# A change to a kernel

A Trainium2 kernel in raw Bass. Each change is traced through the code before it is run; then its result is given, and at the end why.

## The inputs

From the reference program:

~~~python
D_MODEL = 1024
BATCH = 1
SEQ = 512
DEPTH = 1
DEC_BATCH = 8
DEC_SEQ = 4
PAST_LEN = 2048
PAGE_SIZE = 128
DN_HEADS = 8
DN_HEAD_DIM = 128
DN_WIDTH = DN_HEADS * DN_HEAD_DIM
CONV_W = 4
DN_CONV_CH = 3 * DN_WIDTH
DN_CHUNK = 64
NSA_HEADS = 16
NSA_KV_HEADS = 2
NSA_GROUP = NSA_HEADS // NSA_KV_HEADS
NSA_HEAD_DIM = 64
NSA_WIDTH = NSA_HEADS * NSA_HEAD_DIM
NSA_KV_WIDTH = NSA_KV_HEADS * NSA_HEAD_DIM
CMP_BLOCK = 32
CMP_STRIDE = 16
CMP_RATIO = CMP_BLOCK // CMP_STRIDE
SLC_BLOCK = 64
N_SELECT = 16
WINDOW = 512
Q_BLOCK = 64
N_EXPERTS = 64
TOP_K = 6
N_GROUPS = 8
TOPK_GROUPS = 4
D_EXPERT = 256
D_SHARED = 256
ROUTED_SCALE = 2.5
MOE_BLOCK = 128
D_IN_PROJ = 4 * DN_WIDTH + 2 * DN_HEADS + NSA_WIDTH + 6 * NSA_KV_WIDTH + 3 * NSA_HEADS + 2 * D_MODEL
DEEPNORM_ALPHA = (2.0 * DEPTH) ** 0.25
DEEPNORM_BETA = (8.0 * DEPTH) ** -0.25
LN_EPS = 1e-5
RMS_EPS = 1e-6
NEG = -1e30
FORCE_BONUS = 1e6
F32 = jnp.float32
kernel_name = 'hybrid_gdn_nsa_moe_deepnorm_step'
~~~

The reference program's inputs, by name, type and shape:

~~~text
x_prompt: float32 [1, 512, 1024]
x_sample: float32 [8, 4, 1024]
cache_cmp_kv: float32 [1, 160, 128, 2, 2, 64]
cache_slc_kv: float32 [1, 160, 128, 2, 2, 64]
cache_win_kv: float32 [1, 8, 512, 2, 2, 64]
state_delta_S: float32 [1, 8, 8, 128, 128]
state_delta_conv: float32 [1, 8, 3, 3072]
page_table: int32 [8, 16]
w_in: float32 [1, 1024, 8000]
dn_conv_w: float32 [1, 4, 3072]
dn_A_log: float32 [1, 8]
dn_dt_bias: float32 [1, 8]
dn_norm_w: float32 [1, 128]
nsa_cmp_w1: float32 [1, 2, 2048, 64]
nsa_cmp_pos: float32 [1, 2, 32, 64]
nsa_cmp_w2: float32 [1, 2, 64, 64]
w_out: float32 [1, 1024, 1024]
ln1_g: float32 [1, 1024]
ln1_b: float32 [1, 1024]
w_router: float32 [1, 1024, 64]
b_router: float32 [1, 64]
w_exp_gate: float32 [1, 64, 1024, 256]
w_exp_up: float32 [1, 64, 1024, 256]
w_exp_down: float32 [1, 64, 256, 1024]
w_sh_gate: float32 [1, 1024, 256]
w_sh_up: float32 [1, 1024, 256]
w_sh_down: float32 [1, 256, 1024]
ln2_g: float32 [1, 1024]
ln2_b: float32 [1, 1024]
~~~

## The kernel

This version passes the check below. Parts that the changes do not touch are left out, as marked.

~~~python
from contextlib import ExitStack
import numpy as np
import concourse.bass as bass
from concourse import mybir
D = 1024
NP_TOK = 512
NB, NT = 8, 4
NS_TOK = NB * NT
NTOK = NP_TOK + NS_TOK
PAST, PAGE, NPOOL = 2048, 128, 160
NPG = PAST // PAGE
H, DH = 8, 128
CH = 3 * H * DH
QH, KVH, G, HD = 16, 2, 8, 64
WIN = 512
NE, DE = 64, 256
ALPHA = 2.0 ** 0.25
NEG = -1e30
P = 128
KD = D // P
NTILE = 5
# ... lines 22 to 27 left out
NCMP_P = 31
NCMP_S = 127
NBLK = 33
# ... lines 31 to 36 stand in the diff
COL_QKV, COL_Z, COL_AB, COL_NQ, COL_KV, COL_NG, COL_MG = 0, 3072, 4096, 4112, 5136, 5904, 5952
KVW = COL_MG - COL_KV
SLOPES = [2.0 ** (-(j + 1) / 2.0) for j in range(QH)]
def shape_constants():
# ... lines 41 to 46 left out
    same = (s[:, None] // NT) == (s[None, :] // NT)
# ... lines 48 to 69 left out
    row = np.arange(P)
# ... lines 71 to 73 left out
    key = col // 256 * 256 + col % P * 2 + col // P % 2
# ... lines 75 to 79 left out
    new, rows = [], []
# ... lines 81 to 90 left out
    c["forced"] = np.broadcast_to(np.where((blk == 0) | (blk >= NBLK - 2), 1e6, 0.0), (P, NBLK)).astype(f)
    c["group"] = (row[:, None] // 8 == row[None, :] // 8).astype(f)
# ... lines 93 to 99 stand in the diff
    for br in range(2):
        for j in range(4):
# ... lines 102 to 105 left out
    away = np.broadcast_to(away, (P, 4, QH, 2, 4))
    c["aug_table"] = (-sl[None, None, :, None, None] * away.astype(f)).reshape(P, QH * 32).astype(f)
# ... lines 108 to 114 stand in the diff
    fp32 = mybir.dt.float32
    ALU = mybir.AluOpType
    ACT = mybir.ActivationFunctionType
    AX = mybir.AxisListType
    ctx = ExitStack()
    with ctx:
        def sb(name, shape, dt=fp32):
            return ctx.enter_context(nc.sbuf_tensor(name, shape, dt))
        def sem(name):
            taken.append(nc.alloc_semaphore(name=f"{name}_{stage[0]}"))
            return taken[-1]
# ... lines 126 to 143 left out
        hT = sb("hT", [P, KD, NTOK])
        kvt = sb("kvt", [P, NTILE, KVW])
        ident = sb("ident", [P, P])
        ones = sb("ones", [P, P])
        tri = sb("tri", [P, P])
# ... lines 149 to 156 left out
        psum = ctx.enter_context(nc.psum_tensor("bank", [P, 8 * 512], fp32))
        banks = [psum[:, i * 512:(i + 1) * 512] for i in range(8)]
# ... lines 159 to 171 left out
        b.at = ARENA - RING * D
        wh = [b(KD, P) for _ in range(RING)]
        b.at = 0
# ... lines 175 to 204 left out
        S = [b(P), b(P)]
# ... lines 206 to 222 left out
        q.at = low
# ... lines 224 to 239 left out
        q.at = tail
# ... lines 241 to 246 left out
        q.at = low
# ... lines 248 to 252 left out
        sums = q(4, QH * 2)
# ... lines 254 to 258 left out
        at = q.at
        PTp.append(q(2, 5 * 512))
        assert q.at <= few, (q.at, few)
        q.at = at
# ... lines 263 to 267 left out
        q.at = low
# ... lines 269 to 275 left out
        q.at = few
# ... lines 277 to 284 left out
        q.at = tail
# ... lines 286 to 300 left out
        spare.at = 0
        spare_flat = kvt.rearrange("p t c -> p (t c)")
# ... lines 303 to 345 left out
        d = Carve()
# ... lines 347 to 363 stand in the diff
        gr = [d(NTILE, G, G) for _ in range(2)]
        v8 = d(NTILE, 8)
        cnt = d(NTILE)
# ... lines 367 to 391 stand in the diff
        hb = sb("hb", [P, 2, H])
        page_ids = sb("page_ids", [1, NB * NPG], mybir.dt.int32)
        page_all = sb("page_all", [P, NB * NPG], mybir.dt.int32)
        pair_ids = sb("pair_ids", [P, NGRP], mybir.dt.int32)
        class Steps:
            def __init__(self, eng, own):
                self.eng, self.own, self.n = eng, own, {}
            def __call__(self, ins, signal=None):
# ... lines 400 to 402 left out
                ins.then_inc(s, 1)
                self.eng.wait_ge(s, self.n[k])
# ... lines 405 to 414 left out
        xt_banked = sem("xt_banked")
# ... lines 416 to 455 left out
        y_banked = sem("y_banked")
# ... lines 457 to 471 left out
        o_banked = sem("o_banked")
# ... lines 473 to 476 left out
        h_ready = sem("h_ready")
# ... lines 478 to 482 left out
        def _(sp):
# ... lines 484 to 492 left out
            sp.dma_start(hb[:, 0, :], io["dn_dt_bias"][0:1, :].to_broadcast([P, H])).then_inc(misc_in, 16)
            sp.dma_start(hb[:, 1, :], io["dn_A_log"][0:1, :].to_broadcast([P, H])).then_inc(misc_in, 16)
            sp.wait_ge(kv_ready, 2 * NTILE)
            for n in range(3):
                cols = slice(n * 256, n * 256 + 256)
                dst = io[("out2", "out3", "out4")[n]][0, 0].rearrange("(t p) s h d -> p t (s h d)", p=P)
                sp.dma_start(dst, kvt[:, 0:4, cols]).then_inc(kv_out, 16)
                rows = kvt[0:NS_TOK, 4, cols]
                if n < 2:
                    dst = io[("out7", "out8")[n]][0].rearrange("b t s h d -> (b t) (s h d)")
                    sp.dma_start(dst, rows).then_inc(kv_out, 16)
# ... lines 504 to 1743 left out
        def _(dve):
# ... lines 1745 to 1906 left out
            def job_max(job):
# ... lines 1908 to 1926 left out
                V.tensor_reduce(neg_s[:, b:b + 1], low_s[:, b, 0:nc_ + 1], AX.X, ALU.min).then_inc(sd_max, 1)
            def top_blocks(job):
# ... lines 1929 to 1937 left out
                V.tensor_scalar(kept[:, pair % 2], sel[:, 1], -1e37, -2.0 ** 100, ALU.is_gt, ALU.mult).then_inc(sel_ready, 1)
# ... lines 1939 to 1983 left out
        r_in = sem("r_in")
        sh_in = sem("sh_in")
        o_banked = sem("o_banked")
# ... lines 1987 to 1994 left out
        sc_exp = sem("sc_exp")
# ... lines 1996 to 2001 stand in the diff
        s_ht_banked = sem("s_ht_banked")
# ... lines 2003 to 2008 left out
        def _(sp):
            sp.dma_start(x1[:, 0:4, :], io["x_prompt"][0].rearrange("(t p) d -> p t d", p=P)).then_inc(d_in, 16)
            sp.dma_start(x1[0:NS_TOK, 4, :], io["x_sample"].rearrange("b t d -> (b t) d")).then_inc(d_in, 16)
            for n, name in enumerate(("ln1_g", "ln1_b", "ln2_g", "ln2_b")):
                sp.dma_start(lnw[:, n], io[name].to_broadcast([P, D])).then_inc(d_in, 16)
# ... lines 2014 to 2029 stand in the diff
            for t in range(NTILE):
# ... lines 2031 to 2037 left out
                last.then_inc(o_banked, 1)
            for t in range(NTILE):
                t0, n = tok(t)
                pe.wait_ge(x1_ready, t + 1)
                for half in range(2):
# ... lines 2043 to 2045 left out
                    for k in range(4):
# ... lines 2047 to 2053 stand in the diff
                    last = mm(banks[6][0:n, t * NE:(t + 1) * NE], xT[:, k, t0:t0 + n], wr[:, k], start=(k == 0), stop=(k == KD - 1))
            last.then_inc(lg_banked, 1)
            pe.wait_ge(sh_in, 48)
            for t in range(NTILE):
# ... lines 2058 to 2072 left out
                        last = mm(banks[2 + half][0:n, :], shs[2][:, f * P:f * P + n], shd[:, f, half * 512:half * 512 + 512],
                                  start=(f == 0), stop=(f == 1))
# ... lines 2075 to 2083 stand in the diff
        @block.scalar
        def _(sc):
# ... lines 2086 to 2101 left out
            for t in range(NTILE):
                n = tok(t)[1]
                sc.wait_ge(s_gu_banked, t + 1)
                actv(shs[0][0:n], banks[0][0:n, 0:DE], ACT.Silu).then_inc(s_sg_ready, 1)
# ... lines 2106 to 2111 stand in the diff
            V = nc.vector
            dve.wait_ge(d_in, 16 * 6)
# ... lines 2114 to 2122 left out
            for t in range(NTILE):
                n = tok(t)[1]
                dve.wait_ge(o_banked, t + 1)
                for half in range(2):
                    cs = slice(half * 512, half * 512 + 512)
# ... lines 2128 to 2134 stand in the diff
            step(V.tensor_copy(score[:, 0:4], banks[6][:, 0:4 * NE].rearrange("p (t e) -> p t e", e=NE)))
            step(V.tensor_copy(score[0:NS_TOK, 4], banks[6][0:NS_TOK, 4 * NE:5 * NE]), lg_saved)
# ... lines 2137 to 2155 left out
            wide = gs.rearrange("p t (o i) -> p t o i", o=1).to_broadcast([P, NTILE, G, G])
# ... lines 2157 to 2173 left out
            for n in range(6):
                sh = 1 << n
                step(V.tensor_copy(pre2[:, :, 0:sh], pre[:, :, 0:sh]))
                step(V.tensor_tensor(pre2[:, :, sh:], pre[:, :, sh:], pre[:, :, 0:NE - sh], ALU.add))
                pre, pre2 = pre2, pre
# ... lines 2179 to 2185 stand in the diff
            step(V.tensor_scalar(cnt, cnt, ROUTED_SCALE, None, ALU.mult))
# ... lines 2187 to 2217 stand in the diff
        xt_saved_v = sem("xt_saved_v")
        gu_banked = sem("gu_banked")
        sg_ready = sem("sg_ready")
        h_ready = sem("h_ready")
        ht_banked = sem("ht_banked")
        ht_saved = sem("ht_saved")
        y_banked = sem("y_banked")
        ys_a = sem("ys_a")
# ... lines 2226 to 2387 stand in the diff
        xg_in = sem("xg_in")
        y_out = sem("y_out")
        pool_turns = sem("pool_turns")
        sp_turns = sem("sp_turns")
        dve_turns = sem("dve_turns")
# ... lines 2393 to 2399 stand in the diff
        gu_banked = sem("gu_banked")
        sg_ready = sem("sg_ready")
        h_ready = sem("h_ready")
        ht_banked = sem("ht_banked")
        ht_saved = sem("ht_saved")
        y_banked = sem("y_banked")
# ... lines 2406 to 2409 left out
        def for_each_expert(eng, expert, before=None):
            flag = eng.value_load(over_i[0:1, 0:1])
            with eng.If(flag > 0):
                with eng.Fori(0, PASSES) as r:
                    if before is not None:
                        before(r)
                    with eng.Fori(0, NE) as e:
                        expert(e, r * NE + e + 1)
# ... lines 2418 to 2424 stand in the diff
                sp.wait_ge(y_banked, n)
                sp.sem_inc(sp_turns, 1)
            for_each_expert(sp, expert)
        @block.gpsimd
        def _(pool):
            def expert(e, n):
                pool.wait_ge(list_ready, n)
                pool.sem_inc(pool_turns, 1)
                nc.gpsimd.indirect_dma_start(out=xg[0], out_offset=None, in_=x1_rows,
                                             in_offset=bass.IndirectOffsetOnAxis(ap=rows_i[:, 0, 0:1], axis=0),
                                             bounds_check=NTOK - 1, oob_is_err=False).then_inc(xg_in, 16)
                pool.wait_ge(ys_ready, n)
                pool.sem_inc(pool_turns, 1)
                nc.gpsimd.indirect_dma_start(out=y_rows, out_offset=bass.IndirectOffsetOnAxis(ap=rows_i[:, 0, 1:2], axis=0),
                                             in_=ys[0], in_offset=None,
                                             bounds_check=NTOK * TOP_K - 1, oob_is_err=False).then_inc(y_out, 16)
                pool.wait_ge(y_out, n * 16)
                pool.sem_inc(pool_turns, 1)
            for_each_expert(pool, expert)
        @block.tensor
        def _(pe):
            mm, tr = nc.tensor.matmul, nc.tensor.transpose
# ... lines 2447 to 2453 stand in the diff
                for k in range(KD):
                    last = tr(banks[k // 4][:, k % 4 * P:(k % 4 + 1) * P], xg[0][:, k * P:(k + 1) * P], ident[:, :])
                last.then_inc(xt_banked, 1)
                pe.wait_ge(w_in, n * 48)
                pe.wait_ge(xt_saved, n)
                for k in range(KD):
                    last = mm(banks[2][:, :], xgT[:, k], wgu[0][:, k], start=(k == 0), stop=(k == KD - 1))
                last.then_inc(gu_banked, 1)
                pe.wait_ge(h_ready, n)
                for f in range(2):
                    last = tr(banks[3][:, f * P:(f + 1) * P], hid[:, f * P:(f + 1) * P], ident[:, :])
                last.then_inc(ht_banked, 1)
                pe.wait_ge(ht_saved, n)
                for half in range(2):
                    for f in range(2):
                        last = mm(banks[4 + half][:, :], hidT[:, f], wde[0][:, f, half * 512:half * 512 + 512], start=(f == 0), stop=(f == 1))
                last.then_inc(y_banked, 1)
            for_each_expert(pe, expert)
        @block.scalar
        def _(sc):
            actv = nc.scalar.activation
            def expert(e, n):
                sc.wait_ge(xt_banked, n)
                actv(xgT[:, 0:4], banks[0][:, :].rearrange("p (k n) -> p k n", k=4), ACT.Copy)
                actv(xgT[:, 4:8], banks[1][:, :].rearrange("p (k n) -> p k n", k=4), ACT.Copy).then_inc(xt_saved, 1)
                sc.wait_ge(gu_banked, n)
                actv(sg, banks[2][:, 0:DE], ACT.Silu).then_inc(sg_ready, 1)
                sc.wait_ge(ht_banked, n)
                actv(hidT, banks[3][:, 0:2 * P].rearrange("p (f n) -> p f n", f=2), ACT.Copy).then_inc(ht_saved, 1)
            for_each_expert(sc, expert)
        @block.vector
        def _(dve):
            V = nc.vector
            def next_slots(r):
                V.tensor_scalar(pos, pos, float(-P), None, ALU.add).then_inc(pos_moved, 1)
                dve.wait_ge(pos_moved, r + 1)
                dve.sem_inc(dve_turns, 1)
            def expert(e, n):
# ... lines 2492 to 2509 stand in the diff
        dve_step = sem("dve_step")
# ... lines 2511 to 2520 left out
        def _(sp):
# ... lines 2522 to 2534 left out
        def _(sc):
# ... lines 2536 to 2543 left out
        def _(dve):
# ... lines 2545 to 2576 left out
    arrays, io = {}, {}
# ... lines 2578 to 2581 left out
        io[name] = nc.dram_tensor(f"in_{name}", v.shape, mybir.dt.from_np(v.dtype), kind="ExternalInput").ap()
# ... lines 2583 to 2587 left out
~~~

## The check

Each version is built for the chip and then run in the instruction-level simulator with its race detector on. The run must end, and the outputs must be finite and agree with the reference within bounds. A version can fail by a data race, a semaphore race, a deadlock, NaN or inf, wrong values, a read of memory that it has not written, or a refusal by the build. The simulator fills memory that was never written with NaN and refuses most reads of bytes that still belong to an earlier tile.

## Change 1, to the kernel above

~~~diff
--- before.py
+++ after.py
@@ -31,6 +31,9 @@
 TOP_K = 6
 ROUTED_SCALE = 2.5
 ARENA = 38720
+FIXED = 3
+WIDE = [0, 1, 2] + [7 + 5 * n for n in range(11)]
+FAR = 8192
 RING = 6
 GRING = 20
 NGRP = NB * NPG // 2
@@ -93,7 +96,16 @@
     c["kv_rows"] = np.stack([rh == 0, rh == 1], 1).astype(f)
     gi = np.arange(8)
     t = np.arange(NTILE)[None, :] * P + i[:, None]
-    c["tokens"] = np.stack([t + 1, t * TOP_K], 2).reshape(P, NTILE * 2).astype(f)
+    back = FAR - 2 * t
+    c["tokens"] = np.stack([back // 256 * 256, back % 256, FAR + 2 - 2 * TOP_K * t], 2).reshape(P, NTILE * 3).astype(f)
+    e = np.arange(NE)
+    rank_of = np.zeros(NE)
+    rank_of[WIDE + [n for n in range(NE) if n not in WIDE]] = e
+    first = np.where(e < FIXED, 1e6, 0) - e
+    c["routing"] = np.concatenate([np.broadcast_to(first, (P, NE)), np.broadcast_to(rank_of, (P, NE)), first[i % NE, None],
+                                   i[:, None] % NE], 1).astype(f)
+    c["lists"] = np.concatenate([np.broadcast_to(i, (P, P)), np.broadcast_to(i % 64, (P, P)),
+                                 np.broadcast_to(np.where(np.isin(e, WIDE), P, 64), (P, NE)), FAR + i[:, None] // 64], 1).astype(f)
     c["pair_row"] = (i[:, None] % 64).astype(f)
     sl = np.array(SLOPES, f)
     aug = np.zeros((64, 2, 2, 4, P), f)
@@ -108,7 +120,6 @@
     c["key_slope"] = (i[:, None].astype(f) * sl[None, :]).astype(f)
     upper = np.where(i[:, None] <= i[None, :], 3e38, NEG)
     c["tri_cap"] = np.concatenate([upper, upper], 1).astype(f)
-    c["slots"] = np.broadcast_to(i, (P, P)).astype(f)
     c["before8"] = np.broadcast_to((gi[None, :] < gi[:, None]).reshape(1, 64), (P, 64)).astype(f)
     return c
 def build(nc, io):
@@ -347,17 +358,19 @@
         d.at = KD * NTOK
         x1 = d(NTILE, D)
         lnw = d(4, D)
-        R = d(NTILE, 3, NE)
+        Rb = d(NTILE * 9 * NE // 2).bitcast(bf16).rearrange("p (t c e) -> p t c e", t=NTILE, c=9)
         pos = d(NTILE, NE)
-        slots = d(P)
+        lists = d(2 * P + NE + 1)
+        slots, slots_half, room, far = lists[:, 0:P], lists[:, P:2 * P], lists[:, 2 * P:2 * P + NE], lists[:, 2 * P + NE:]
         bnst = d(2, 6)
         lnst = d(4)
         keep_d = d.at
         wout = [v[:, 0:KD // 2 * D].rearrange("p (k n) -> p k n", n=D) for v in flat]
         wr = d(KD, NE)
         brow = d(NE)
-        tokens = d(NTILE, 2)
+        tokens = d(NTILE, 3)
         before8 = d(G, G)
+        routing = d(2 * NE + 2)
         rt = [d(NTILE, NE) for _ in range(6)]
         m8 = d(NTILE, G, 8)
         gs = d(NTILE, G)
@@ -367,25 +380,38 @@
         shgu = d(KD, 2 * DE)
         shd = d(2, D)
         shs = [d(DE) for _ in range(3)]
-        assert d.at <= ARENA
+        loads_end = d.at
+        d.at = keep_d + 4000
+        d.at = loads_end - 2048 - 3 * DE - 4096
+        mask2 = d(NTILE, 2, NE)
+        maskg = d(NTILE, 2, NE)
+        maskgT = d(NTILE, P)
+        value = d(NTILE, 2, NE)
+        rest = d(NTILE, 2, NE)
+        key = d(NE)
+        perm = d(NE)
+        ranks = d(2)
+        assert d.at <= loads_end - 2048 - 3 * DE
+        d.at = ARENA - 2 * (KD * 2 * DE + 2 * D)
+        assert loads_end <= d.at, (loads_end, d.at)
+        wgu = [d(KD, 2 * DE), d(KD, 2 * DE), hT.rearrange("p k n -> p (k n)")[:, 0:KD * 2 * DE].rearrange("p (k n) -> p k n", k=KD)]
+        wde = [d(2, D), d(2, D), spare_flat[:, 0:2 * D].rearrange("p (k n) -> p k n", k=2)]
         d.at = keep_d
-        wgu = [d(KD, 2 * DE), d(KD, 2 * DE)]
-        wde = [d(2, D), d(2, D)]
-        onehot = [d(NTILE, P), d(NTILE, P)]
+        onehot = [d(NTILE * P // 2).bitcast(bf16).rearrange("p (t s) -> p t s", t=NTILE) for _ in range(2)]
         xg = [d(D), d(D)]
         xgT = d(KD, P)
         sg = d(DE)
         hid = d(DE)
         hidT = d(2, P)
         ys = [d(D), d(D)]
-        lgate = d(4, 1)
-        lempty = d(4, 2)
-        assert d.at <= ARENA
+        vals = d(4, 3)
+        assert d.at <= ARENA - 2 * (KD * 2 * DE + 2 * D)
         d.at = keep_d
         y6 = [d(TOP_K, D), d(TOP_K, D)]
         assert d.at <= ARENA
         rows_i = sb("rows_i", [P, 4, 2], mybir.dt.int32)
         over_i = sb("over_i", [1, 1], mybir.dt.int32)
+        expert_ids = sb("expert_ids", [1, NE], mybir.dt.int32)
         x1_rows = nc.dram_tensor("x1_rows", (NTOK, D), fp32).ap()
         y_rows = nc.dram_tensor("y_rows", (NTOK * TOP_K, D), fp32).ap()
         tk = {n: sb(n, [P, NTILE, H]) for n in ("beta", "gg", "gcum", "bg", "kd", "glast", "hbeta", "tmpa", "tmpb", "tmpc")}
@@ -1996,6 +2022,13 @@
         lg_saved = sem("lg_saved")
         mask_ready = sem("mask_ready")
         pos_banked = sem("pos_banked")
+        maskg_ready = sem("maskg_ready")
+        maskg_banked = sem("maskg_banked")
+        maskg_saved = sem("maskg_saved")
+        cnt_banked = sem("cnt_banked")
+        perm_ready = sem("perm_ready")
+        perm_banked = sem("perm_banked")
+        first_in = sem("first_in")
         s_gu_banked = sem("s_gu_banked")
         s_sg_ready = sem("s_sg_ready")
         s_h_ready = sem("s_h_ready")
@@ -2014,16 +2047,26 @@
             sp.dma_start(wr, io["w_router"][0].rearrange("(k p) n -> p k n", p=P)).then_inc(r_in, 16)
             sp.dma_start(brow, io["b_router"].to_broadcast([P, NE])).then_inc(r_in, 16)
             sp.dma_start(before8, io["before8"].rearrange("p (a b) -> p a b", a=G)).then_inc(r_in, 16)
-            sp.dma_start(tokens, io["tokens"].rearrange("p (t c) -> p t c", c=2)).then_inc(r_in, 16)
-            sp.dma_start(slots, io["slots"]).then_inc(r_in, 16)
+            sp.dma_start(tokens, io["tokens"].rearrange("p (t c) -> p t c", c=3)).then_inc(r_in, 16)
+            sp.dma_start(routing, io["routing"]).then_inc(r_in, 16)
+            sp.dma_start(lists, io["lists"]).then_inc(r_in, 16)
             sp.dma_start(shgu[:, :, 0:DE], io["w_sh_gate"][0].rearrange("(k p) n -> p k n", p=P)).then_inc(sh_in, 16)
             sp.dma_start(shgu[:, :, DE:], io["w_sh_up"][0].rearrange("(k p) n -> p k n", p=P)).then_inc(sh_in, 16)
             sp.dma_start(shd, io["w_sh_down"][0].rearrange("(k p) n -> p k n", p=P)).then_inc(sh_in, 16)
+            def first_weights(i):
+                for n, name in enumerate(("w_exp_gate", "w_exp_up")):
+                    sp.dma_start(wgu[i][:, :, n * DE:(n + 1) * DE], io[name][0, i].rearrange("(k p) n -> p k n", p=P)).then_inc(first_in, 16)
+                sp.dma_start(wde[i], io["w_exp_down"][0, i].rearrange("(k p) n -> p k n", p=P)).then_inc(first_in, 16)
+            first_weights(0)
+            first_weights(1)
             for t in range(NTILE):
                 t0, n = tok(t)
                 sp.wait_ge(x1_ready, t + 1)
                 sp.dma_start(x1_rows[t0:t0 + n], x1[0:n, t]).then_inc(x1_out, 16)
+            sp.wait_ge(o_banked, NTILE)
+            first_weights(2)
             sp.wait_ge(x1_out, 16 * NTILE)
+            sp.wait_ge(first_in, 16 * 9)
         @block.tensor
         def _(pe):
             mm, tr = nc.tensor.matmul, nc.tensor.transpose
@@ -2047,7 +2090,7 @@
                         last = tr(banks[4 + i % 2][:, k * P:k * P + n], x1[0:n, t, (4 * half + k) * P:(4 * half + k + 1) * P], ident[0:n, 0:n])
                     last.then_inc(x1t_banked, 1)
             pe.wait_ge(x1t_ready, 2 * NTILE)
-            pe.wait_ge(r_in, 80)
+            pe.wait_ge(r_in, 96)
             for t in range(NTILE):
                 t0, n = tok(t)
                 for k in range(KD):
@@ -2075,9 +2118,26 @@
                 last.then_inc(s_y_banked, 1)
             pe.wait_ge(mask_ready, 1)
             mask = rt[1]
+            for u in range(NTILE):
+                mm(banks[7][:, 320:384], ones[:, :], mask2[:, u, 0], start=(u == 0), stop=(u == NTILE - 1))
+            for u in range(NTILE):
+                last = mm(banks[7][:, 384:386], mask2[:, u].rearrange("p a e -> p (a e)"), ones[:, 0:2], start=(u == 0), stop=(u == NTILE - 1))
+            last.then_inc(cnt_banked, 1)
+            pe.wait_ge(maskg_ready, 1)
+            for t in range(NTILE):
+                last = tr(banks[4 + t // 4][:, t % 4 * P:t % 4 * P + P], maskg[:, t].rearrange("p a e -> p (a e)"), ident[:, :])
+            last.then_inc(maskg_banked, 1)
+            pe.wait_ge(maskg_saved, 1)
+            pe.wait_ge(perm_ready, 1)
+            for t in range(NTILE):
+                for a_ in range(2):
+                    rows = slice(a_ * 64, a_ * 64 + 64)
+                    mm(banks[2 + t // 4][:, t % 4 * P + a_ * NE:t % 4 * P + a_ * NE + NE], maskgT[rows, t], perm[rows], start=True, stop=True)
+            mm(banks[6][0:1, 320:384], routing[0:64, 2 * NE + 1:2 * NE + 2], perm[0:64], start=True, stop=True).then_inc(perm_banked, 1)
+            pe.wait_ge(mask_ready, 2)
             for t in range(NTILE):
                 for u in range(t + 1):
-                    last = mm(banks[7][:, t * NE:(t + 1) * NE], (tri if u == t else ones)[:, :], mask[:, u], start=(u == 0), stop=(u == t))
+                    mm(banks[7][:, t * NE:(t + 1) * NE], (tri if u == t else ones)[:, :], mask[:, u], start=(u == 0), stop=(u == t))
             for u in range(NTILE):
                 last = mm(banks[7][:, 320:384], ones[:, :], mask[:, u], start=(u == 0), stop=(u == 4))
             last.then_inc(pos_banked, 1)
@@ -2106,6 +2166,9 @@
                 sc.wait_ge(s_ht_banked, t + 1)
                 actv(shs[2].rearrange("p (f n) -> p f n", f=2)[:, :, 0:n], banks[1][:, 0:2 * P].rearrange("p (f n) -> p f n", f=2)[:, :, 0:n],
                      ACT.Copy).then_inc(s_ht_saved, 1)
+            sc.wait_ge(maskg_banked, 1)
+            actv(maskgT[:, 0:4], banks[4].rearrange("p (t n) -> p t n", t=4), ACT.Copy)
+            actv(maskgT[:, 4], banks[5][:, 0:P], ACT.Copy).then_inc(maskg_saved, 1)
         @block.vector
         def _(dve):
             step = Steps(dve, dve_step)
@@ -2128,7 +2191,7 @@
                     step(V.scalar_tensor_tensor(x1[0:n, t, cs], x1[0:n, t, cs], ALPHA, banks[2 * (t % 2) + half][0:n, :], ALU.mult, ALU.add), res_ready)
                 norm(t, t, 0, x1_ready)
             dve.wait_ge(lg_banked, 1)
-            dve.wait_ge(r_in, 80)
+            dve.wait_ge(r_in, 96)
             score, sel_, tmp, tmp2, pre, pre2 = rt
             mask = sel_
             step(V.memset(score[:, 4], 0.0))
@@ -2179,7 +2242,7 @@
             step(V.tensor_tensor(pre, pre, cnt.rearrange("p (t o) -> p t o", o=1).to_broadcast([P, NTILE, NE]), ALU.is_le))
             step(V.tensor_tensor(tmp2, tmp2, pre, ALU.mult))
             step(V.tensor_tensor(tmp, tmp, tmp2, ALU.add))
-            G_ = R[:, :, 2]
+            G_ = maskg[:, :, 1]
             step(V.tensor_tensor(G_, score, tmp, ALU.mult))
             step(V.tensor_reduce(cnt, G_, AX.X, ALU.add))
             step(V.reciprocal(cnt, cnt))
@@ -2187,31 +2250,56 @@
             step(V.tensor_tensor(G_, G_, cnt.rearrange("p (t o) -> p t o", o=1).to_broadcast([P, NTILE, NE]), ALU.mult))
             for p0 in (32, 64):
                 step(V.memset(tmp[p0:2 * p0, 4], 0.0))
-            step(V.tensor_copy(mask, tmp), mask_ready)
+            V.tensor_copy(mask2[:, :, 0], tmp)
+            step(V.tensor_copy(mask2[:, :, 1], tmp), mask_ready)
+            step(V.tensor_copy(maskg[:, :, 0], tmp), maskg_ready)
+            Rp = [Rb[:, :, 3 * n:3 * n + 3] for n in range(3)]
+            for n in range(2):
+                V.tensor_copy(Rp[n][:, :, 0], tokens[:, :, n:n + 1].to_broadcast([P, NTILE, NE]))
+            V.memset(Rp[2][:, :, 0], 0.0)
+            dve.wait_ge(cnt_banked, 1)
+            step(V.scalar_tensor_tensor(key, banks[7][:, 320:384], 64.0, routing[:, 0:NE], ALU.mult, ALU.add))
+            step(V.scalar_tensor_tensor(ranks[:, 0:1], banks[7][:, 384:385], 64.0, routing[:, 2 * NE:2 * NE + 1], ALU.mult, ALU.add))
+            step(V.tensor_scalar(key, key, ranks[:, 0:1], None, ALU.is_gt))
+            step(V.tensor_reduce(ranks[:, 1:2], key, AX.X, ALU.add))
+            step(V.tensor_scalar(perm, routing[:, NE:2 * NE], ranks[:, 1:2], None, ALU.is_equal), perm_ready)
+            dve.wait_ge(perm_banked, 1)
+            sorted_ = banks[2].rearrange("p (t a e) -> p t a e", t=4, a=2)
+            V.tensor_copy(mask[:, 0:4], sorted_[:, :, 0])
+            step(V.tensor_copy(mask[:, 4], banks[3][:, 0:NE]), mask_ready)
+            V.tensor_copy(value[:, 0:4, 1], sorted_[:, :, 1])
+            V.tensor_copy(value[:, 4, 1], banks[3][:, NE:2 * NE])
+            step(V.tensor_copy(expert_ids[0:1, :], banks[6][0:1, 320:384]))
             step(V.tensor_copy(pre, mask))
             for n in range(6):
                 sh = 1 << n
                 step(V.tensor_copy(pre2[:, :, 0:sh], pre[:, :, 0:sh]))
                 step(V.tensor_tensor(pre2[:, :, sh:], pre[:, :, sh:], pre[:, :, 0:NE - sh], ALU.add))
                 pre, pre2 = pre2, pre
-            step(V.tensor_copy(R[:, :, 0], tokens[:, :, 0:1].to_broadcast([P, NTILE, NE])))
-            step(V.tensor_tensor(R[:, :, 1], pre, tokens[:, :, 1:2].to_broadcast([P, NTILE, NE]), ALU.add))
+            step(V.tensor_scalar(pre, pre, -2.0, None, ALU.mult))
+            step(V.tensor_tensor(value[:, :, 0], pre, tokens[:, :, 2:3].to_broadcast([P, NTILE, NE]), ALU.add))
+            step(V.tensor_copy(Rp[0][:, :, 1:3], value))
+            step(V.tensor_tensor(rest, value, Rp[0][:, :, 1:3], ALU.subtract))
+            step(V.tensor_copy(Rp[1][:, :, 1:3], rest))
+            step(V.tensor_tensor(rest, rest, Rp[1][:, :, 1:3], ALU.subtract))
+            step(V.tensor_copy(Rp[2][:, :, 1:3], rest))
             dve.wait_ge(pos_banked, 1)
             step(V.tensor_tensor(pos, banks[7][:, 0:NTILE * NE].rearrange("p (t e) -> p t e", e=NE), mask, ALU.mult))
             step(V.tensor_scalar(pos, pos, -1.0, None, ALU.add))
-            step(V.tensor_reduce(cnt[:, 0:1], banks[7][:, 320:384], AX.X, ALU.max))
-            step(V.tensor_scalar(over_i[0:1, 0:1], cnt[0:1, 0:1], float(P), None, ALU.is_gt))
+            step(V.tensor_tensor(key[0:1], banks[7][0:1, 320:384], room[0:1], ALU.subtract))
+            step(V.tensor_reduce(cnt[0:1, 0:1], key[0:1], AX.X, ALU.max))
+            step(V.tensor_scalar(over_i[0:1, 0:1], cnt[0:1, 0:1], 0.0, None, ALU.is_gt))
         block_ctx.close()
         end_block()
-        we_in = [sem("we_in0"), sem("we_in1")]
-        wd_in = [sem("wd_in0"), sem("wd_in1")]
+        we_in = [sem(f"we_in{n}") for n in range(3)]
+        wd_in = [sem(f"wd_in{n}") for n in range(3)]
         xg_in = [sem("xg_in0"), sem("xg_in1")]
         y_out = [sem("y_out0"), sem("y_out1")]
         xg_zeroed = sem("xg_zeroed")
         pool_turns = sem("pool_turns")
         onehot_ready = sem("onehot_ready")
         list_banked = sem("list_banked")
-        empty_ready = sem("empty_ready")
+        vals_ready = sem("vals_ready")
         list_ready = sem("list_ready")
         xt_banked = sem("xt_banked")
         xt_saved_a = sem("xt_saved_a")
@@ -2226,162 +2314,210 @@
         ys_v = sem("ys_v")
         block_ctx = ExitStack()
         block = block_ctx.enter_context(nc.Block())
-        LAST = NE - 4
-        def reached(eng, s, value):
-            if not isinstance(value, int) or value > 0:
-                eng.wait_ge(s, value)
-        def all_experts(eng, expert):
-            for u in range(4):
-                expert(u, u // 2, u, False)
-            with eng.Fori(1, NE // 4 - 1) as it:
-                for u in range(4):
-                    expert(4 * it + u, 2 * it + u // 2, u, False)
-            for u in range(4):
-                expert(LAST + u, (LAST + u) // 2, u, True)
+        def wide_before(i):
+            return len([w for w in WIDE if w < i])
         @block.sync
         def _(sp):
-            def load(e, u):
+            def refill(i, b):
+                sp.wait_ge(gu_banked, i + 1)
+                e = sp.value_load(expert_ids[0:1, bass.ds(i + 3, 1)], min_val=0, max_val=NE - 1)
                 one = bass.ds(e, 1)
                 for n, name in enumerate(("w_exp_gate", "w_exp_up")):
-                    sp.dma_start(wgu[u][:, :, n * DE:(n + 1) * DE], io[name][0, one].rearrange("o (k p) n -> p (o k) n", p=P)).then_inc(we_in[u], 16)
-            def load_down(e, u):
-                sp.dma_start(wde[u], io["w_exp_down"][0, bass.ds(e, 1)].rearrange("o (k p) n -> p (o k) n", p=P)).then_inc(wd_in[u], 16)
-            for u in range(2):
-                load(u, u)
-                load_down(u, u)
-            with sp.Fori(0, NE // 2 - 1) as it:
-                for u in range(2):
-                    sp.wait_ge(gu_banked, 2 * it + (u + 1))
-                    load(2 * it + (u + 2), u)
-                    sp.wait_ge(y_banked, 2 * it + (u + 1))
-                    load_down(2 * it + (u + 2), u)
+                    sp.dma_start(wgu[b][:, :, n * DE:(n + 1) * DE], io[name][0, one].rearrange("o (k p) n -> p (o k) n", p=P)).then_inc(we_in[b], 16)
+                sp.wait_ge(y_banked, i + 1)
+                sp.dma_start(wde[b], io["w_exp_down"][0, one].rearrange("o (k p) n -> p (o k) n", p=P)).then_inc(wd_in[b], 16)
+            with sp.Fori(0, (NE - 3) // 3) as it:
+                for b in range(3):
+                    refill(3 * it + b, b)
+            refill(NE - 4, 0)
         @block.gpsimd
         def _(pool):
-            def gather(e, u):
-                pool.wait_ge(list_ready, e + 1)
+            x1_halves = x1_rows.rearrange("n (h d) -> (n h) d", h=2)
+            y_halves = y_rows.rearrange("n (h d) -> (n h) d", h=2)
+            def gather(i):
+                pool.wait_ge(list_ready, i + 1)
+                if i >= 2:
+                    pool.wait_ge(xt_banked, i - 1)
                 pool.sem_inc(pool_turns, 1)
-                nc.gpsimd.indirect_dma_start(out=xg[u % 2], out_offset=None, in_=x1_rows,
-                                             in_offset=bass.IndirectOffsetOnAxis(ap=rows_i[:, u, 0:1], axis=0),
-                                             bounds_check=NTOK - 1, oob_is_err=False).then_inc(xg_in[u % 2], 16)
-            def scatter(e, u):
-                pool.wait_ge(ys_a, e + 1)
-                pool.wait_ge(ys_v, e + 1)
+                wide = i in WIDE
+                nc.gpsimd.indirect_dma_start(out=xg[i % 2] if wide else xg[i % 2][:, 0:512], out_offset=None, in_=x1_rows if wide else x1_halves,
+                                             in_offset=bass.IndirectOffsetOnAxis(ap=rows_i[:, i % 4, 0:1], axis=0),
+                                             bounds_check=NTOK * (1 if wide else 2) - 1, oob_is_err=False).then_inc(xg_in[i % 2], 16)
+            def scatter(i):
+                pool.wait_ge(ys_a, i + 1)
+                wide = i in WIDE
+                if wide:
+                    pool.wait_ge(ys_v, wide_before(i) + 1)
                 pool.sem_inc(pool_turns, 1)
-                nc.gpsimd.indirect_dma_start(out=y_rows, out_offset=bass.IndirectOffsetOnAxis(ap=rows_i[:, u, 1:2], axis=0),
-                                             in_=ys[u % 2], in_offset=None,
-                                             bounds_check=NTOK * TOP_K - 1, oob_is_err=False).then_inc(y_out[u % 2], 16)
+                nc.gpsimd.indirect_dma_start(out=y_rows if wide else y_halves,
+                                             out_offset=bass.IndirectOffsetOnAxis(ap=rows_i[:, i % 4, 1:2], axis=0),
+                                             in_=ys[i % 2] if wide else ys[i % 2][:, 0:512], in_offset=None,
+                                             bounds_check=NTOK * TOP_K * (1 if wide else 2) - 1, oob_is_err=False).then_inc(y_out[i % 2], 16)
             for u in range(2):
                 nc.gpsimd.memset(xg[u], 0.0).then_inc(xg_zeroed, 1)
             pool.wait_ge(xg_zeroed, 2)
-            gather(0, 0)
-            gather(1, 1)
-            def expert(e, half, u, last):
-                if not last or u < 2:
-                    gather(e + 2, (u + 2) % 4)
-                scatter(e, u)
-            all_experts(pool, expert)
+            gather(0)
+            gather(1)
+            for i in range(NE):
+                if i >= 1:
+                    scatter(i - 1)
+                if i + 2 < NE:
+                    gather(i + 2)
+            scatter(NE - 1)
             pool.wait_ge(y_out[0], 16 * NE // 2)
             pool.wait_ge(y_out[1], 16 * NE // 2)
         @block.tensor
         def _(pe):
             mm, tr = nc.tensor.matmul, nc.tensor.transpose
-            def make_list(e, u):
-                pe.wait_ge(onehot_ready, e + 1)
-                reached(pe, list_ready, e)
+            def make_list(i):
+                pe.wait_ge(onehot_ready, i + 1)
+                if i >= 1:
+                    pe.wait_ge(vals_ready, i)
                 for t in range(NTILE):
-                    last = mm(banks[7][:, 0:3], onehot[u % 2][:, t], R[:, t, :, bass.ds(e, 1)].rearrange("p c o -> p (c o)"),
-                              start=(t == 0), stop=(t == NTILE - 1))
+                    last = mm(banks[7][:, 0:9], onehot[i % 2][:, t], Rb[:, t, :, i], start=(t == 0), stop=(t == NTILE - 1))
                 last.then_inc(list_banked, 1)
-            def turn(e, u):
-                pe.wait_ge(xg_in[u % 2], (e // 2 + 1) * 16 if isinstance(e, int) else (e - u % 2) * 8 + 16)
+            def turn(i):
+                pe.wait_ge(xg_in[i % 2], 16 * (i // 2 + 1))
+                if i >= 1:
+                    pe.wait_ge(xt_saved_a, i)
+                    pe.wait_ge(xt_saved_v, max(wide_before(i), 1))
+                for k in range(KD if i in WIDE else 4):
+                    last = tr(banks[k // 4][:, k % 4 * P:(k % 4 + 1) * P], xg[i % 2][:, k * P:(k + 1) * P], ident[:, :])
+                last.then_inc(xt_banked, 1)
+            def gate_up(i):
+                b = i % 3
+                if i >= 3:
+                    pe.wait_ge(we_in[b], 32 * (i // 3))
+                pe.wait_ge(xt_saved_a, i + 1)
+                if i >= 1:
+                    pe.wait_ge(h_ready, i)
+                if i in WIDE:
+                    pe.wait_ge(xt_saved_v, wide_before(i) + 1)
                 for k in range(KD):
-                    last = tr(banks[k // 4][:, k % 4 * P:(k % 4 + 1) * P], xg[u % 2][:, k * P:(k + 1) * P], ident[:, :])
-                last.then_inc(xt_banked, 1)
-            def expert(e, half, u, last):
-                pe.wait_ge(we_in[u % 2], half * 32 + 32)
-                pe.wait_ge(xt_saved_a, e + 1)
-                pe.wait_ge(xt_saved_v, e + 1)
-                reached(pe, h_ready, e)
-                for k in range(KD):
-                    ins = mm(banks[2][:, :], xgT[:, k], wgu[u % 2][:, k], start=(k == 0), stop=(k == KD - 1))
-                ins.then_inc(gu_banked, 1)
-                if not last or u < 3:
-                    turn(e + 1, (u + 1) % 4)
-                pe.wait_ge(h_ready, e + 1)
-                reached(pe, ht_saved, e)
+                    if i in WIDE:
+                        last = mm(banks[2], xgT[:, k], wgu[b][:, k], start=(k == 0), stop=(k == KD - 1))
+                    else:
+                        for n in range(2):
+                            last = mm(banks[2][n * 64:n * 64 + 64, 0:DE], xgT[:, k % 4, k // 4 * 64:k // 4 * 64 + 64],
+                                      wgu[b][:, k, n * DE:n * DE + DE], start=(k == 0), stop=(k == KD - 1))
+                last.then_inc(gu_banked, 1)
+            def turn_hidden(i):
+                pe.wait_ge(h_ready, i + 1)
+                if i >= 1:
+                    pe.wait_ge(ht_saved, i)
                 for f in range(2):
-                    ins = tr(banks[3][:, f * P:(f + 1) * P], hid[:, f * P:(f + 1) * P], ident[:, :])
-                ins.then_inc(ht_banked, 1)
-                if not last or u < 2:
-                    make_list(e + 2, u)
-                pe.wait_ge(wd_in[u % 2], half * 16 + 16)
-                pe.wait_ge(ht_saved, e + 1)
-                reached(pe, ys_a, e)
-                reached(pe, ys_v, e)
-                for n in range(2):
-                    for f in range(2):
-                        ins = mm(banks[4 + n][:, :], hidT[:, f], wde[u % 2][:, f, n * 512:n * 512 + 512], start=(f == 0), stop=(f == 1))
-                ins.then_inc(y_banked, 1)
-            make_list(0, 0)
-            make_list(1, 1)
-            turn(0, 0)
-            all_experts(pe, expert)
+                    if i in WIDE:
+                        last = tr(banks[3][:, f * P:(f + 1) * P], hid[:, f * P:(f + 1) * P], ident[:, :])
+                    else:
+                        last = tr(banks[3][:, f * 64:(f + 1) * 64], hid[64:P, f * P:(f + 1) * P], ident[64:P, 64:P])
+                last.then_inc(ht_banked, 1)
+            def down(i):
+                b = i % 3
+                if i >= 3:
+                    pe.wait_ge(wd_in[b], 16 * (i // 3))
+                pe.wait_ge(ht_saved, i + 1)
+                if i >= 1:
+                    pe.wait_ge(ys_a, i)
+                    pe.wait_ge(ys_v, max(wide_before(i), 1))
+                for f in range(2):
+                    for n in range(2):
+                        cols = slice(n * 512, n * 512 + 512)
+                        if i in WIDE:
+                            last = mm(banks[4 + n], hidT[:, f], wde[b][:, f, cols], start=(f == 0), stop=(f == 1))
+                        else:
+                            last = mm(banks[4 + i % 2][n * 64:n * 64 + 64, :], hidT[:, 0, f * 64:f * 64 + 64], wde[b][:, f, cols],
+                                      start=(f == 0), stop=(f == 1))
+                last.then_inc(y_banked, 1)
+            make_list(0)
+            make_list(1)
+            turn(0)
+            for i in range(NE):
+                gate_up(i)
+                if i >= 1:
+                    down(i - 1)
+                turn_hidden(i)
+                if i + 1 < NE:
+                    turn(i + 1)
+                if i + 2 < NE:
+                    make_list(i + 2)
+            down(NE - 1)
         @block.scalar
         def _(sc):
             actv = nc.scalar.activation
-            def save_rows(e):
-                sc.wait_ge(xt_banked, e + 1)
-                actv(xgT[:, 0:4], banks[0][:, :].rearrange("p (k n) -> p k n", k=4), ACT.Copy).then_inc(xt_saved_a, 1)
-            def expert(e, half, u, last):
-                sc.wait_ge(gu_banked, e + 1)
-                reached(sc, h_ready, e)
-                actv(sg, banks[2][:, 0:DE], ACT.Silu).then_inc(sg_ready, 1)
-                if not last or u < 3:
-                    save_rows(e + 1)
-                sc.wait_ge(ht_banked, e + 1)
-                reached(sc, y_banked, e)
-                actv(hidT, banks[3][:, 0:2 * P].rearrange("p (f n) -> p f n", f=2), ACT.Copy).then_inc(ht_saved, 1)
-                sc.wait_ge(y_banked, e + 1)
-                reached(sc, y_out[u % 2], half * 16)
-                actv(ys[u % 2][:, 0:512], banks[4][:, :], ACT.Copy).then_inc(ys_a, 1)
+            def save_rows(i):
+                sc.wait_ge(xt_banked, i + 1)
+                actv(xgT[:, 0:4], banks[0].rearrange("p (k n) -> p k n", k=4), ACT.Copy).then_inc(xt_saved_a, 1)
+            def save_out(i):
+                sc.wait_ge(y_banked, i + 1)
+                if i >= 2:
+                    sc.wait_ge(y_out[i % 2], 16 * (i // 2))
+                actv(ys[i % 2][:, 0:512], banks[4] if i in WIDE else banks[4 + i % 2], ACT.Copy).then_inc(ys_a, 1)
             save_rows(0)
-            all_experts(sc, expert)
+            for i in range(NE):
+                sc.wait_ge(gu_banked, i + 1)
+                if i >= 1:
+                    sc.wait_ge(h_ready, i)
+                if i in WIDE:
+                    actv(sg, banks[2][:, 0:DE], ACT.Silu).then_inc(sg_ready, 1)
+                else:
+                    actv(sg[64:P], banks[2][0:64, 0:DE], ACT.Silu).then_inc(sg_ready, 1)
+                if i >= 1:
+                    save_out(i - 1)
+                sc.wait_ge(ht_banked, i + 1)
+                w = P if i in WIDE else 64
+                actv(hidT.rearrange("p f n -> p (f n)")[:, 0:2 * w], banks[3][:, 0:2 * w], ACT.Copy).then_inc(ht_saved, 1)
+                if i + 1 < NE:
+                    save_rows(i + 1)
+            save_out(NE - 1)
         @block.vector
         def _(dve):
             V = nc.vector
-            def match(e, u):
-                reached(dve, list_banked, e - 1)
-                V.tensor_tensor(onehot[u % 2], slots.rearrange("p (o s) -> p o s", o=1).to_broadcast([P, NTILE, P]),
-                                pos[:, :, bass.ds(e, 1)].to_broadcast([P, NTILE, P]), ALU.is_equal).then_inc(onehot_ready, 1)
-            def keep_list(e, u):
-                dve.wait_ge(list_banked, e + 1)
-                V.tensor_scalar(lempty[:, u], banks[7][:, 0:2], 0.0, 1e5, ALU.is_equal, ALU.mult).then_inc(empty_ready, 1)
-                V.tensor_copy(lgate[:, u], banks[7][:, 2:3])
-                dve.wait_ge(empty_ready, e + 1)
-                V.scalar_tensor_tensor(rows_i[:, u], banks[7][:, 0:2], -1.0, lempty[:, u], ALU.add, ALU.add).then_inc(list_ready, 1)
-            def save_rows(e):
-                dve.wait_ge(xt_banked, e + 1)
-                V.tensor_copy(xgT[:, 4:8], banks[1][:, :].rearrange("p (k n) -> p k n", k=4)).then_inc(xt_saved_v, 1)
-            def expert(e, half, u, last):
-                if not last or u < 2:
-                    match(e + 2, u)
-                dve.wait_ge(sg_ready, e + 1)
-                reached(dve, ht_banked, e)
-                V.scalar_tensor_tensor(hid, sg, lgate[:, u], banks[2][:, DE:], ALU.mult, ALU.mult).then_inc(h_ready, 1)
-                if not last or u < 3:
-                    save_rows(e + 1)
-                if not last or u < 2:
-                    reached(dve, y_out[u % 2], half * 16)
-                    keep_list(e + 2, (u + 2) % 4)
-                dve.wait_ge(y_banked, e + 1)
-                reached(dve, y_out[u % 2], half * 16)
-                V.tensor_copy(ys[u % 2][:, 512:], banks[5][:, :]).then_inc(ys_v, 1)
-            match(0, 0)
-            keep_list(0, 0)
-            match(1, 1)
-            keep_list(1, 1)
+            def match(i):
+                if i >= 2:
+                    dve.wait_ge(list_banked, i - 1)
+                which = slots if i in WIDE else slots_half
+                V.tensor_tensor(onehot[i % 2], which.rearrange("p (o s) -> p o s", o=1).to_broadcast([P, NTILE, P]),
+                                pos[:, :, i:i + 1].to_broadcast([P, NTILE, P]), ALU.is_equal).then_inc(onehot_ready, 1)
+            def keep_list(i):
+                dve.wait_ge(list_banked, i + 1)
+                if i >= 4:
+                    dve.wait_ge(y_out[i % 2], 16 * (i // 2 - 1))
+                V.tensor_reduce(vals[:, i % 4], banks[7][:, 0:9].rearrange("p (a c) -> p c a", a=3), AX.X, ALU.add).then_inc(vals_ready, 1)
+                dve.wait_ge(vals_ready, i + 1)
+                if i in WIDE:
+                    V.tensor_scalar(rows_i[:, i % 4], vals[:, i % 4, 0:2], -0.5, FAR / 2.0, ALU.mult, ALU.add).then_inc(list_ready, 1)
+                else:
+                    V.tensor_scalar(rows_i[:, i % 4], vals[:, i % 4, 0:2], -1.0, far, ALU.mult, ALU.add).then_inc(list_ready, 1)
+            def save_rows(i):
+                dve.wait_ge(xt_banked, i + 1)
+                V.tensor_copy(xgT[:, 4:8], banks[1].rearrange("p (k n) -> p k n", k=4)).then_inc(xt_saved_v, 1)
+            def save_out(i):
+                dve.wait_ge(y_banked, i + 1)
+                if i >= 2:
+                    dve.wait_ge(y_out[i % 2], 16 * (i // 2))
+                V.tensor_copy(ys[i % 2][:, 512:], banks[5]).then_inc(ys_v, 1)
+            match(0)
+            keep_list(0)
+            match(1)
+            keep_list(1)
+            match(2)
             save_rows(0)
-            all_experts(dve, expert)
+            for i in range(NE):
+                dve.wait_ge(sg_ready, i + 1)
+                if i >= 1:
+                    dve.wait_ge(ht_banked, i)
+                if i in WIDE:
+                    V.scalar_tensor_tensor(hid, sg, vals[:, i % 4, 2:3], banks[2][:, DE:], ALU.mult, ALU.mult).then_inc(h_ready, 1)
+                else:
+                    V.scalar_tensor_tensor(hid[64:P], sg[64:P], vals[64:P, i % 4, 2:3], banks[2][64:P, 0:DE], ALU.mult, ALU.mult).then_inc(h_ready, 1)
+                if i >= 1 and i - 1 in WIDE:
+                    save_out(i - 1)
+                if i + 1 in WIDE:
+                    save_rows(i + 1)
+                if i + 3 < NE:
+                    match(i + 3)
+                if i + 2 < NE:
+                    keep_list(i + 2)
         block_ctx.close()
         end_block()
         w_in = sem("w_in")
@@ -2393,7 +2529,8 @@
         pos_moved = sem("pos_moved")
         onehot_ready = sem("onehot_ready")
         list_banked = sem("list_banked")
-        empty_ready = sem("empty_ready")
+        vals_ready = sem("vals_ready")
+        room_used = sem("room_used")
         list_ready = sem("list_ready")
         xt_banked = sem("xt_banked")
         xt_saved = sem("xt_saved")
@@ -2418,7 +2555,7 @@
         @block.sync
         def _(sp):
             def expert(e, n):
-                one = bass.ds(e, 1)
+                one = bass.ds(sp.value_load(expert_ids[0:1, bass.ds(e, 1)], min_val=0, max_val=NE - 1), 1)
                 sp.dma_start(wgu[0][:, :, 0:DE], io["w_exp_gate"][0, one].rearrange("o (k p) n -> p (o k) n", p=P)).then_inc(w_in, 16)
                 sp.dma_start(wgu[0][:, :, DE:], io["w_exp_up"][0, one].rearrange("o (k p) n -> p (o k) n", p=P)).then_inc(w_in, 16)
                 sp.dma_start(wde[0], io["w_exp_down"][0, one].rearrange("o (k p) n -> p (o k) n", p=P)).then_inc(w_in, 16)
@@ -2447,7 +2584,7 @@
             def expert(e, n):
                 pe.wait_ge(onehot_ready, n)
                 for t in range(NTILE):
-                    last = mm(banks[7][:, 0:3], onehot[0][:, t], R[:, t, :, bass.ds(e, 1)].rearrange("p c o -> p (c o)"),
+                    last = mm(banks[7][:, 0:9], onehot[0][:, t], Rb[:, t, :, bass.ds(e, 1)].rearrange("p c o -> p (c o)"),
                               start=(t == 0), stop=(t == NTILE - 1))
                 last.then_inc(list_banked, 1)
                 pe.wait_ge(xg_in, n * 16)
@@ -2492,18 +2629,21 @@
                 V.tensor_tensor(onehot[0], slots.rearrange("p (o s) -> p o s", o=1).to_broadcast([P, NTILE, P]),
                                 pos[:, :, bass.ds(e, 1)].to_broadcast([P, NTILE, P]), ALU.is_equal).then_inc(onehot_ready, 1)
                 dve.wait_ge(list_banked, n)
-                V.tensor_scalar(lempty[:, 0], banks[7][:, 0:2], 0.0, 1e5, ALU.is_equal, ALU.mult).then_inc(empty_ready, 1)
-                V.tensor_copy(lgate[:, 0], banks[7][:, 2:3])
-                dve.wait_ge(empty_ready, n)
-                V.scalar_tensor_tensor(rows_i[:, 0], banks[7][:, 0:2], -1.0, lempty[:, 0], ALU.add, ALU.add).then_inc(list_ready, 1)
+                V.tensor_reduce(vals[:, 0], banks[7][:, 0:9].rearrange("p (a c) -> p c a", a=3), AX.X, ALU.add).then_inc(vals_ready, 1)
+                dve.wait_ge(vals_ready, n)
+                V.tensor_scalar(rows_i[:, 0], vals[:, 0, 0:2], -0.5, FAR / 2.0, ALU.mult, ALU.add).then_inc(list_ready, 1)
                 dve.wait_ge(sg_ready, n)
                 dve.wait_ge(list_ready, n)
-                V.scalar_tensor_tensor(hid, sg, lgate[:, 0], banks[2][:, DE:], ALU.mult, ALU.mult).then_inc(h_ready, 1)
+                V.scalar_tensor_tensor(hid, sg, vals[:, 0, 2:3], banks[2][:, DE:], ALU.mult, ALU.mult).then_inc(h_ready, 1)
                 dve.wait_ge(y_banked, n)
                 V.tensor_copy(ys[0][:, 0:512], banks[4][:, :])
                 V.tensor_copy(ys[0][:, 512:], banks[5][:, :]).then_inc(ys_ready, 1)
                 dve.wait_ge(y_out, n * 16)
                 dve.sem_inc(dve_turns, 1)
+            V.tensor_tensor(pos, pos, room.rearrange("p (o e) -> p o e", o=1).to_broadcast([P, NTILE, NE]), ALU.subtract).then_inc(room_used, 1)
+            dve.wait_ge(room_used, 1)
+            V.tensor_scalar(pos, pos, float(P), None, ALU.add).then_inc(room_used, 1)
+            dve.wait_ge(room_used, 2)
             for_each_expert(dve, expert, next_slots)
         block_ctx.close()
         end_block()
~~~

### Trace

1. The diff in order.
 - Constants: adds FIXED, WIDE (14 positions) and FAR; `tokens` gets 3 columns; new `routing` (130) and `lists` (321); `slots` goes.
 - Carve: R becomes bf16 Rb with 9 columns; mask2, maskg, maskgT, value, rest, key, perm and ranks lie over shgu; wgu and wde have three buffers, the third in hT and kvt.
 - Router block: new semaphores, first_in loads, r_in at 96, banks 2, 3, 4, 5, 6 and 7 used for the sort.
 - Expert block: unrolled over 64 positions, narrow ones in half rows.
 - Overflow block: expert_ids lookup, vals, pos shifted by room.

2. Constants. `lists` is 128+128+64+1 = 321 and `d(2 * P + NE + 1)` agrees. `routing` is 64+64+1+1 = 130 = 2*NE+2. r_in counts wr, brow, before8, tokens, routing and lists: 96, as both waits say.

3. Space, in floats. 4352 + x1 5120 + lnw 4096 + Rb 1440 + pos 320 + lists 321 + 16 gives keep_d = 15665. Then wr 512, brow 64, tokens 15, before8 64, routing 130, rt 1920, m8 320, gs 40, gr 640, v8 40, cnt 5 give 19415. shgu, shd and shs (6912) give loads_end 26327. The weights start at 38720 - 12288 = 26432, so the assert holds by 105 floats (420 bytes), if Carve adds no padding. The alias region takes 5*640+64+64+2 = 3330 of 4096. The expert buffers end at 22205. In bytes, 26327*4 = 105308 against 105728. The definition of `bf16` is not in the printed lines; this space sum does not rest on it.

4. Can mask2 or maskg overwrite shgu while TensorE still reads it? They start exactly at shgu. TensorE finishes its shared loop before `pe.wait_ge(mask_ready, 1)`; the VectorE side of that loop is left out, so its place before the G_ write cannot be read. Left open. hT and kvt are refilled after `sp.wait_ge(o_banked, NTILE)`.

5. Sort. Counts go to banks[7] 320:384 (free axis) and column 384 (partition axis, from mask2 as 128 stationary columns). The next writes of that bank wait for mask_ready 2, after key is read. perm[e, p] = (rank_of[p] == ranks[e]). Positions in WIDE hold ranks 0 to 13, so positions 0, 1, 2 hold ranks 0, 1, 2. The expert ids come from `routing[0:64, 129]` times perm, one id per position.

6. Which expert sits at positions 0, 1, 2? `first = np.where(e < FIXED, 1e6, 0) - e` gives 1000000, 999999, 999998 for experts 0, 1, 2. The key is 64*count + first. A count is at most 544, so 64*count is at most 34816 and these three do beat all others. Among the three, though, one extra token is worth 64 while the index differs by at most 2. With counts 40, 55, 50 the keys are 1002560, 1003519, 1003198, and the ranks become 2, 0, 1. Expert 1 takes position 0, expert 2 position 1, expert 0 position 2. fp32 holds these values exactly, so rounding does not hide it.

7. Which weights are in the buffers? `first_weights(i)` reads `io[name][0, i]`, a static index, into wgu[i] and wde[i]. `refill` reads expert_ids only at `i + 3`, and `gate_up` for i < 3 takes wgu[i] with no reload. So position 0 multiplies expert 1's tokens by expert 0's weights in the example. Only counts with c0 >= c1 >= c2 make it right. Could the overflow block repair it? It shifts pos by `- room + P` and then -P, so it handles only tokens beyond the room; positions already served are not redone. No line closes this.

8. Lists. value 0 is 8194 - 12t - 2k = 8192 - 2(6t+k-1); wide rows are 4096 - v/2 = 6t+k-1. Narrow rows are 8192 + half - v = 2(6t+k-1)+half. Empty slots give 4096 or 8192, above bounds 543, 3263, 1087 and 6527. The high part is a multiple of 256 up to 8192 and the low part at most 254: both fit bf16. Gates are split three ways, and the sum restores them.

9. Narrow compute. xgT[:, k%4, k//4*64...] picks half 0 or 1 as gathered. Gate goes to banks[2][0:64] and up to [64:128]; start flags clear only the quadrants written, as the Trainium skill's PSUM page states, so the two interleaved groups do not clear each other. sg[64:P], vals[64:P] and banks[2][64:P] meet in one instruction with a single PSUM tensor input. hidT flat 0:128 is read as hidT[:, 0]. Shapes agree.

10. Waits. Refills: 20 trips cover positions 3 to 62 and refill(60, 0) loads 63; position 3 waits we_in[0] 32, position 63 waits 672 = 32*21, which is 21 refills of buffer 0. gather(i) waits xt_banked i-1, so turn(i-2) has read the buffer. keep_list(4) waits y_out[0] 16, scatter(0); scatter(2) cannot raise it early, since ys(2) itself waits for 16. keep_list(63) waits 480, the 30 odd scatters up to 59.

11. Deadlock? In trip i VectorE does match(i+3), needing list_banked i+2, from make_list(i+1) in TensorE's trip i-1. turn(i+1) needs xt_saved_v of wide positions before i+1, saved by trip i-1. down(i-1) for i = 8 (position 7 wide) needs ys_a 7 and ys_v 3, for positions 0 to 2. DVE save_out(7) comes after h_ready 9, while down(7) is queued before turn_hidden(8). No cycle appears.

12. Weighing. Space, lists, narrow layout and semaphores come out sound in the printed lines. The fault is the order of the three preloaded experts: it leaves finite numbers, the affected tokens going through another expert's weights. It depends on the inputs: about one count order in six is harmless, and a loose bound could hide three experts of 64. The forecast is wrong values.

Verdict before the run: it gives wrong values (chance of passing: 27 in 100).

### Result

The version failed with a data race.

~~~text
PsumBankConflict: PSUM bank conflict (core 0): PE WRITE(bank) and the earlier PE WRITE(bank) both use PSUM bank 2, partitions 0-31, and nothing orders them: the earlier instruction is PE instruction #4042 and engine PE is only synchronized with PE instructions through #4041. PSUM collision: two Tensor Engine matmuls from different row tiles (stationary operands at SBUF partitions 0 and 64, tiling mode 64x128) write the same PSUM bank quadrant (partitions 0-127 and 0-127) without ordering. The PE array runs different row tiles of one tiling mode concurrently; on trn2 this is NRT error 1004 (PSUM_COLLISION) at 4 or more fp32 columns per matmul and silently wrong sums at 1-2 columns.
Prior Instruction I-10429 :  PE Matmult wait:S[perm_ready_2]>=1 out=[dt.float32@bank_set+1024:[[4096, 128], [1, 64]]] in=[dt.float32@arena_set+22679:[[38720, 64], [1, 64]], dt.float32@arena_set+20695:[[38720, 64], [1, 128]]] start_tensor_calc=True stop_tensor_calc=True tile_size=(64, 128) tile_position=(0, 0) 
Current Instruction I-10430 :  PE Matmult out=[dt.float32@bank_set+1088:[[4096, 128], [1, 64]]] in=[dt.float32@arena_set+2500759:[[38720, 64], [1, 64]], dt.float32@arena_set+2498775:[[38720, 64], [1, 128]]] start_tensor_calc=True stop_tensor_calc=True tile_size=(64, 128) tile_position=(64, 0) 
~~~

## Trying a fix

The message names PE instruction I-10429, reading SBUF partitions from 0 at tile_position (0, 0), and I-10430, reading from partition 64 at (64, 0). Both write bank 2 on partitions 0-127, at columns 0:64 and 64:128. They are the two turns of `for a_ in range(2)` at t = 0, which the change added. `banks[2 + t // 4]` depends on t only, so both row tiles share a bank; disjoint columns do not help, and queue order does not separate row tiles. Giving each its own bank cures this. Five blocks of 64 fill 320 of 512 columns, so `banks[2 + a_]` fits and needs no extra wait; the copies must follow. The other printed narrow matmuls differ in column tile or keep one row tile. Steps 6 and 7 found a separate fault, the order of experts 0, 1 and 2; it is mended by spacing their keys.

~~~diff
--- before.py
+++ after.py
@@ -102,5 +102,5 @@
     rank_of = np.zeros(NE)
     rank_of[WIDE + [n for n in range(NE) if n not in WIDE]] = e
-    first = np.where(e < FIXED, 1e6, 0) - e
+    first = np.where(e < FIXED, 1e6 * (FIXED - e), 0) - e
     c["routing"] = np.concatenate([np.broadcast_to(first, (P, NE)), np.broadcast_to(rank_of, (P, NE)), first[i % NE, None],
                                    i[:, None] % NE], 1).astype(f)
@@ -2133,5 +2133,5 @@
                 for a_ in range(2):
                     rows = slice(a_ * 64, a_ * 64 + 64)
-                    mm(banks[2 + t // 4][:, t % 4 * P + a_ * NE:t % 4 * P + a_ * NE + NE], maskgT[rows, t], perm[rows], start=True, stop=True)
+                    mm(banks[2 + a_][:, t * NE:(t + 1) * NE], maskgT[rows, t], perm[rows], start=True, stop=True)
             mm(banks[6][0:1, 320:384], routing[0:64, 2 * NE + 1:2 * NE + 2], perm[0:64], start=True, stop=True).then_inc(perm_banked, 1)
             pe.wait_ge(mask_ready, 2)
@@ -2265,9 +2265,7 @@
             step(V.tensor_scalar(perm, routing[:, NE:2 * NE], ranks[:, 1:2], None, ALU.is_equal), perm_ready)
             dve.wait_ge(perm_banked, 1)
-            sorted_ = banks[2].rearrange("p (t a e) -> p t a e", t=4, a=2)
-            V.tensor_copy(mask[:, 0:4], sorted_[:, :, 0])
-            step(V.tensor_copy(mask[:, 4], banks[3][:, 0:NE]), mask_ready)
-            V.tensor_copy(value[:, 0:4, 1], sorted_[:, :, 1])
-            V.tensor_copy(value[:, 4, 1], banks[3][:, NE:2 * NE])
+            sorted_ = [banks[2 + n][:, 0:NTILE * NE].rearrange("p (t e) -> p t e", e=NE) for n in range(2)]
+            step(V.tensor_copy(mask, sorted_[0]), mask_ready)
+            V.tensor_copy(value[:, :, 1], sorted_[1])
             step(V.tensor_copy(expert_ids[0:1, :], banks[6][0:1, 320:384]))
             step(V.tensor_copy(pre, mask))
~~~

Bank 2 now takes only row tile 0 and bank 3 only row tile 64, and the copies read the same 320 columns of each. The spaced keys reach 3,034,816 at most, exact in fp32, and 34,816 of count cannot bridge a gap of about a million. The main risk is a fault in the later expert block that this stop hid; a smaller one is that `perm_banked` rides on the last matmul, in another row tile than the one before it. Chance of passing: 66 in 100.

The patched version passed the check.

The pass confirms that separate banks remove the collision, and that the new layout and its VectorE copies agree; the patched version was not run on a chip. The bank change cures the race, adds no wait and gives up nothing of the sort. The hunk that spaces the keys was not tested alone, so the run does not prove that it was needed. The printed lines show no other place to mend.

## Why change 1 failed

The deciding rule is in the Trainium skill's PSUM page: different row tiles may not access one PSUM bank at the same time, and software has to keep them apart. Before the change there was no sort, and the printed position matmuls read all 128 partitions.

The second fault has its own rule: a buffer loaded by a fixed expert index needs a position that no token count can move.

A chip would meet this fault too: the page reports measured error 1004 at 4 or more fp32 columns, and each matmul here writes 64.

The trace in hindsight. Step 5 left the gap; what it states holds. It followed the sort from `perm` straight to the expert ids and never examined the matmuls that read `maskgT[rows, t]` and `perm[rows]`. Step 12 then called the semaphores sound, named the expert order as the only fault and forecast wrong values, while the run stopped at a data race. Writing out both values of `a_` for one t would have shown two row tiles, one bank, and no wait between. Step 9 considered interleaved groups in bank 2, but those differ in output partitions, not in row tile.

The space sum of step 3 holds: carried on through the alias region, it puts `maskgT` at 20695 and `perm` at 22679, as printed.

Step 8 has a small slip: `far` is `FAR + i[:, None] // 64`, so an empty narrow slot gives 8193 on partitions 64 to 127, not 8192. It is above the bounds as well, so nothing follows from it.

The second fault, in steps 6 and 7, follows from the code: experts 0, 1 and 2 were ordered by count while `first_weights` loaded fixed ones. The first run stopped on the race, and no run kept the old keys with the race gone. The patched version removes it with `1e6 * (FIXED - e)`: `first` is 3000000, 1999999 and 999998, gaps of 1000001 that 64 times at most 544 tokens cannot close.

To carry over. When a change gives TensorE matmuls operands in different row tiles, here partition slices that start at 0 and 64, list each matmul's row tile beside its output bank and quadrants.
